# Projection block: a deeper weight staging buffer, a new load order on the sync queue, and the per-head squares moved from the vector to the scalar engine

A Trainium2 kernel in raw Bass, reviewed for correctness before it was run.

## The reference

~~~python
import math
import jax
import jax.numpy as jnp
from jax import lax
import numpy as np
D_MODEL = 1024
BATCH = 1
SEQ = 256
DEPTH = 2
DEC_BATCH = 1
DEC_SEQ = 1024
PAST_LEN = 256
GRID_W = 64
HEAD_DIM = 64
A_HEADS = 8
A_KV_HEADS = 2
A_GROUP = A_HEADS // A_KV_HEADS
A_WIDTH = A_HEADS * HEAD_DIM
B_HEADS = 4
B_QK_DIM = 32
B_V_DIM = 64
B_WIDTH = B_HEADS * B_V_DIM
C_HEADS = 4
C_DK = 32
C_DV = 64
C_WIDTH = C_HEADS * C_DV
GATE_RANK = 16
GLA_TAU = 16.0
CHUNK = 64
D_MIX = A_WIDTH + B_WIDTH + C_WIDTH
Q_BLOCK = 128
ROPE_THETA = 10000.0
EPS = 1e-6
IN_SIZES = (A_WIDTH, A_KV_HEADS * HEAD_DIM, A_KV_HEADS * HEAD_DIM,
            B_HEADS * 2 * B_QK_DIM, B_HEADS * 2 * B_QK_DIM, B_WIDTH,
            C_HEADS * C_DK, C_HEADS * C_DK, C_WIDTH, 2 * GATE_RANK, D_MIX)
IN_WIDTH = sum(IN_SIZES)
kernel_name = 'hybrid_diffusion_parallel_heads_step'
def rms_norm(x, g):
    xf = x.astype(jnp.float32)
    y = xf * lax.rsqrt(jnp.mean(xf * xf, axis=-1, keepdims=True) + EPS)
    return (y * g.astype(jnp.float32)).astype(x.dtype)
def split_heads(t, n_heads):
    b, l, _ = t.shape
    return t.reshape(b, l, n_heads, -1).transpose(0, 2, 1, 3)
def merge_heads(t):
    b, n, l, d = t.shape
    return t.transpose(0, 2, 1, 3).reshape(b, l, n * d)
def rope_1d(x, pos):
    half = x.shape[-1] // 2
    freq = ROPE_THETA ** (-jnp.arange(half, dtype=jnp.float32) / half)
    ang = pos.astype(jnp.float32)[:, None] * freq[None, :]
    cos, sin = jnp.cos(ang), jnp.sin(ang)
    xf = x.astype(jnp.float32)
    x1, x2 = xf[..., :half], xf[..., half:]
    return jnp.concatenate([x1 * cos - x2 * sin, x2 * cos + x1 * sin], axis=-1)
def rope_2d(x, pos_row, pos_col):
    d = x.shape[-1] // 2
    return jnp.concatenate([rope_1d(x[..., :d], pos_row), rope_1d(x[..., d:], pos_col)], axis=-1).astype(x.dtype)
def sweep_query_blocks(attend, q):
    lead = q.shape[:-2]
    lq, d = q.shape[-2], q.shape[-1]
    nb = lq // Q_BLOCK
    qb = jnp.moveaxis(q.reshape(*lead, nb, Q_BLOCK, d), -3, 0)
    ob = lax.map(attend, qb)
    return jnp.moveaxis(ob, 0, -3).reshape(*lead, lq, ob.shape[-1])
def gqa_attention(q, k, v):
    scale = q.shape[-1] ** -0.5
    def attend(qb):
        s = jnp.einsum('bkgqd,bksd->bkgqs', qb, k).astype(jnp.float32) * scale
        p = jax.nn.softmax(s, axis=-1).astype(v.dtype)
        return jnp.einsum('bkgqs,bksd->bkgqd', p, v)
    return sweep_query_blocks(attend, q)
def diff_attention(q, k, v, lam):
    scale = B_QK_DIM ** -0.5
    k1, k2 = k[..., :B_QK_DIM], k[..., B_QK_DIM:]
    lam32 = lam.astype(jnp.float32)
    def attend(qb):
        s1 = jnp.einsum('bhqd,bhsd->bhqs', qb[..., :B_QK_DIM], k1).astype(jnp.float32) * scale
        s2 = jnp.einsum('bhqd,bhsd->bhqs', qb[..., B_QK_DIM:], k2).astype(jnp.float32) * scale
        a = jax.nn.softmax(s1, axis=-1) - lam32 * jax.nn.softmax(s2, axis=-1)
        return jnp.einsum('bhqs,bhsd->bhqd', a.astype(v.dtype), v)
    return sweep_query_blocks(attend, q)
def gla_scan(q, k, v, g, s0):
    b, h, l, _ = q.shape
    n = l // CHUNK
    def to_chunks(t):
        return jnp.moveaxis(t.reshape(b, h, n, CHUNK, t.shape[-1]), 2, 0)
    mask = jnp.tril(jnp.ones((CHUNK, CHUNK), dtype=bool))
    def step(s, inp):
        qc, kc, vc, gc = inp
        cum = jnp.cumsum(gc, axis=-2)
        q_t = qc * jnp.exp(cum)
        k_t = kc * jnp.exp(-cum)
        a = jnp.where(mask, jnp.einsum('bhid,bhjd->bhij', q_t, k_t), 0.0)
        o = jnp.einsum('bhid,bhde->bhie', q_t, s) + jnp.einsum('bhij,bhje->bhie', a, vc)
        last = cum[..., -1:, :]
        s_new = jnp.exp(last)[..., 0, :, None] * s + jnp.einsum('bhjd,bhje->bhde', kc * jnp.exp(last - cum), vc)
        return s_new, o
    s_fin, o = lax.scan(step, s0, (to_chunks(q), to_chunks(k), to_chunks(v), to_chunks(g)))
    o = jnp.moveaxis(o, 0, 2).reshape(b, h, l, v.shape[-1])
    return o, s_fin
def gla_bidirectional(q, k, v, g_f, g_b, s_f0, s_b0):
    o_f, s_f = gla_scan(q, k, v, g_f, s_f0)
    flip = lambda t: jnp.flip(t, axis=2)
    o_b, s_b = gla_scan(flip(q), flip(k), flip(v), flip(g_b), s_b0)
    return o_f + flip(o_b), s_f, s_b
def trunk_layer(x, mod, lp, lam, lam_init, pos, ctx):
    (g_pre, g_post, w_in, w_out, a_q_gain, a_k_gain, b_out_gain,
     c_w_f, c_b_f, c_w_b, c_b_b, c_out_gain) = lp
    bsz, l, _ = x.shape
    f32 = jnp.float32
    shift, scale, gate = jnp.split(mod, 3, axis=-1)
    h = rms_norm(x, g_pre) * (1.0 + scale[:, None, :]) + shift[:, None, :]
    z = h @ w_in
    (a_q, a_k, a_v, b_q, b_k, b_v, c_q, c_k, c_v, c_lr, u) = jnp.split(
        z, np.cumsum(IN_SIZES)[:-1].tolist(), axis=-1)
    a_q = rms_norm(split_heads(a_q, A_HEADS), a_q_gain)
    a_k = rms_norm(split_heads(a_k, A_KV_HEADS), a_k_gain)
    a_v = split_heads(a_v, A_KV_HEADS)
    b_q = split_heads(b_q, B_HEADS)
    b_k = split_heads(b_k, B_HEADS)
    b_v = split_heads(b_v, B_HEADS)
    c_q = split_heads(c_q, C_HEADS).astype(f32) * (C_DK ** -0.5)
    c_k = split_heads(c_k, C_HEADS).astype(f32)
    c_v = split_heads(c_v, C_HEADS).astype(f32)
    g_f = split_heads(jax.nn.log_sigmoid((c_lr[..., :GATE_RANK] @ c_w_f + c_b_f).astype(f32)) / GLA_TAU, C_HEADS)
    g_b = split_heads(jax.nn.log_sigmoid((c_lr[..., GATE_RANK:] @ c_w_b + c_b_b).astype(f32)) / GLA_TAU, C_HEADS)
    if ctx is None:
        a_k_all, a_v_all, b_k_all, b_v_all = a_k, a_v, b_k, b_v
        s_f0 = jnp.zeros((bsz, C_HEADS, C_DK, C_DV), f32)
        s_b0 = jnp.zeros((bsz, C_HEADS, C_DK, C_DV), f32)
    else:
        pos_row, pos_col = pos
        ck_a, cv_a, ck_b, cv_b, cs_f, cs_b = ctx
        a_q = rope_2d(a_q, pos_row, pos_col)
        a_k = rope_2d(a_k, pos_row, pos_col)
        b_q = jnp.concatenate([rope_2d(b_q[..., :B_QK_DIM], pos_row, pos_col),
                               rope_2d(b_q[..., B_QK_DIM:], pos_row, pos_col)], axis=-1)
        b_k = jnp.concatenate([rope_2d(b_k[..., :B_QK_DIM], pos_row, pos_col),
                               rope_2d(b_k[..., B_QK_DIM:], pos_row, pos_col)], axis=-1)
        a_k_all = jnp.concatenate([ck_a.astype(a_k.dtype), a_k], axis=2)
        a_v_all = jnp.concatenate([cv_a.astype(a_v.dtype), a_v], axis=2)
        b_k_all = jnp.concatenate([ck_b.astype(b_k.dtype), b_k], axis=2)
        b_v_all = jnp.concatenate([cv_b.astype(b_v.dtype), b_v], axis=2)
        s_f0 = cs_f.astype(f32)
        s_b0 = cs_b.astype(f32)
    o_a = gqa_attention(a_q.reshape(bsz, A_KV_HEADS, A_GROUP, l, HEAD_DIM), a_k_all, a_v_all)
    o_a = o_a.reshape(bsz, A_HEADS, l, HEAD_DIM)
    o_b = rms_norm(diff_attention(b_q, b_k_all, b_v_all, lam), b_out_gain) * (1.0 - lam_init)
    o_c, s_f, s_b = gla_bidirectional(c_q, c_k, c_v, g_f, g_b, s_f0, s_b0)
    o_c = rms_norm(o_c.astype(x.dtype), c_out_gain)
    mixed = jnp.concatenate([merge_heads(o_a), merge_heads(o_b), merge_heads(o_c)], axis=-1) * jax.nn.silu(u)
    y = mixed @ w_out
    x_new = x + gate[:, None, :] * rms_norm(y, g_post)
    if ctx is None:
        return x_new, (a_k, a_v, b_k, b_v, s_f.astype(x.dtype), s_b.astype(x.dtype))
    return x_new, None
def setup_inputs(seed: int = 0) -> dict:
    key = jax.random.key(seed)
    ks = jax.random.split(key, 28)
    f32 = jnp.float32
    def nrm(k, shape, s):
        return jax.random.normal(k, shape, f32) * s
    return {
        'x_prompt': nrm(ks[0], (BATCH, SEQ, D_MODEL), 1.0),
        'x_sample': nrm(ks[1], (DEC_BATCH, DEC_SEQ, D_MODEL), 1.0),
        'c': nrm(ks[2], (DEC_BATCH, D_MODEL), 1.0),
        'cache_a_k': nrm(ks[3], (DEC_BATCH, DEPTH, A_KV_HEADS, PAST_LEN, HEAD_DIM), 1.0),
        'cache_a_v': nrm(ks[4], (DEC_BATCH, DEPTH, A_KV_HEADS, PAST_LEN, HEAD_DIM), 1.0),
        'cache_b_k': nrm(ks[5], (DEC_BATCH, DEPTH, B_HEADS, PAST_LEN, 2 * B_QK_DIM), 1.0),
        'cache_b_v': nrm(ks[6], (DEC_BATCH, DEPTH, B_HEADS, PAST_LEN, B_V_DIM), 1.0),
        'state_c_fwd': nrm(ks[7], (DEC_BATCH, DEPTH, C_HEADS, C_DK, C_DV), 1.0),
        'state_c_bwd': nrm(ks[8], (DEC_BATCH, DEPTH, C_HEADS, C_DK, C_DV), 1.0),
        'c_ctx': nrm(ks[9], (D_MODEL,), 1.0),
        'w_mod': nrm(ks[10], (DEPTH, D_MODEL, 3 * D_MODEL), D_MODEL ** -0.5),
        'b_mod': nrm(ks[11], (DEPTH, 3 * D_MODEL), 0.02),
        'g_pre': 1.0 + nrm(ks[12], (DEPTH, D_MODEL), 0.02),
        'g_post': 1.0 + nrm(ks[13], (DEPTH, D_MODEL), 0.02),
        'w_in': nrm(ks[14], (DEPTH, D_MODEL, IN_WIDTH), D_MODEL ** -0.5),
        'w_out': nrm(ks[15], (DEPTH, D_MIX, D_MODEL), D_MIX ** -0.5),
        'a_q_gain': 1.0 + nrm(ks[16], (DEPTH, HEAD_DIM), 0.02),
        'a_k_gain': 1.0 + nrm(ks[17], (DEPTH, HEAD_DIM), 0.02),
        'b_lambda_q1': nrm(ks[18], (DEPTH, B_QK_DIM), 0.1),
        'b_lambda_k1': nrm(ks[19], (DEPTH, B_QK_DIM), 0.1),
        'b_lambda_q2': nrm(ks[20], (DEPTH, B_QK_DIM), 0.1),
        'b_lambda_k2': nrm(ks[21], (DEPTH, B_QK_DIM), 0.1),
        'b_out_gain': 1.0 + nrm(ks[22], (DEPTH, B_V_DIM), 0.02),
        'c_gate_w_fwd': nrm(ks[23], (DEPTH, GATE_RANK, C_HEADS * C_DK), GATE_RANK ** -0.5),
        'c_gate_b_fwd': nrm(ks[24], (DEPTH, C_HEADS * C_DK), 0.02),
        'c_gate_w_bwd': nrm(ks[25], (DEPTH, GATE_RANK, C_HEADS * C_DK), GATE_RANK ** -0.5),
        'c_gate_b_bwd': nrm(ks[26], (DEPTH, C_HEADS * C_DK), 0.02),
        'c_out_gain': 1.0 + nrm(ks[27], (DEPTH, C_DV), 0.02),
    }
def reference(x_prompt, x_sample, c, cache_a_k, cache_a_v, cache_b_k, cache_b_v, state_c_fwd, state_c_bwd,
              c_ctx, w_mod, b_mod, g_pre, g_post, w_in, w_out, a_q_gain, a_k_gain,
              b_lambda_q1, b_lambda_k1, b_lambda_q2, b_lambda_k2, b_out_gain,
              c_gate_w_fwd, c_gate_b_fwd, c_gate_w_bwd, c_gate_b_bwd, c_out_gain):
    rows = x_sample.shape[1] // GRID_W
    t = jnp.arange(rows * GRID_W)
    pos = (t // GRID_W, t % GRID_W)
    lam_base = (jnp.exp(jnp.sum(b_lambda_q1.astype(jnp.float32) * b_lambda_k1.astype(jnp.float32), axis=-1))
                - jnp.exp(jnp.sum(b_lambda_q2.astype(jnp.float32) * b_lambda_k2.astype(jnp.float32), axis=-1)))
    y_p, y_s = x_prompt, x_sample
    ctx_layers = []
    for l in range(DEPTH):
        lam_init = 0.8 - 0.6 * math.exp(-0.3 * l)
        lam = lam_base[l] + lam_init
        lp = (g_pre[l], g_post[l], w_in[l], w_out[l], a_q_gain[l], a_k_gain[l], b_out_gain[l],
              c_gate_w_fwd[l], c_gate_b_fwd[l], c_gate_w_bwd[l], c_gate_b_bwd[l], c_out_gain[l])
        mod_ctx = (jax.nn.silu(c_ctx) @ w_mod[l] + b_mod[l])[None, :]
        mod_lat = jax.nn.silu(c) @ w_mod[l] + b_mod[l]
        y_p, ctx_l = trunk_layer(y_p, mod_ctx, lp, lam, lam_init, None, None)
        ctx_cache = (cache_a_k[:, l], cache_a_v[:, l], cache_b_k[:, l], cache_b_v[:, l],
                     state_c_fwd[:, l], state_c_bwd[:, l])
        y_s, _ = trunk_layer(y_s, mod_lat, lp, lam, lam_init, pos, ctx_cache)
        ctx_layers.append(ctx_l)
    new_a_k, new_a_v, new_b_k, new_b_v, new_state_c_fwd, new_state_c_bwd = [
        jnp.stack(ts, axis=1) for ts in zip(*ctx_layers)]
    return (y_p, y_s, new_a_k, new_a_v, new_b_k, new_b_v, new_state_c_fwd, new_state_c_bwd)
_drawn_inputs = setup_inputs
def setup_inputs(seed=0):
    import zlib
    import numpy as np
    out = dict(_drawn_inputs(seed))
    spreads = {}
    factors = {'cache_a_k': 3.579,
     'cache_a_v': 3.151,
     'state_c_fwd': 8.0,
     'state_c_bwd': 8.0,
     'g_post': 3.526,
     'a_q_gain': 8.0,
     'a_k_gain': 2.898,
     'b_lambda_q2': 3.294,
     'b_lambda_k2': 7.119,
     'b_out_gain': 6.753,
     'c_gate_b_fwd': 4.521,
     'c_gate_b_bwd': 5.058,
     'c_out_gain': 6.157}
    for name, (base, spread) in spreads.items():
        noise = np.random.default_rng([zlib.crc32(name.encode()), seed]).standard_normal(out[name].shape)
        drawn = base * np.exp(spread * noise) if base else spread * noise
        out[name] = jnp.asarray(drawn.astype(out[name].dtype))
    for name, factor in factors.items():
        out[name] = (out[name] * factor).astype(out[name].dtype)
    return out
~~~

## The kernel before

This version passed the check below.

Parts that the change does not touch are left out, as marked.

~~~python
from contextlib import ExitStack
import concourse.bass as bass
from concourse import mybir
F32 = mybir.dt.float32
F32R = mybir.dt.float32r
ACT = mybir.ActivationFunctionType
ALU = mybir.AluOpType
AX_X = mybir.AxisListType.X
P = 128
D_MODEL = 1024
DEPTH = 2
SEQ, DEC_SEQ, PAST = 256, 1024, 256
GRID_W = 64
HEAD_DIM = 64
A_HEADS, A_KV = 8, 2
B_HEADS, B_QK, B_V = 4, 32, 64
C_HEADS, C_DK, C_DV = 4, 32, 64
RANK, TAU = 16, 16.0
EPS = 1e-6
ROPE_THETA = 10000.0
KD = D_MODEL // P
TS = DEC_SEQ // P
TP = SEQ // P
T = TS + TP
TOK = T * P
NB = 512
Z_COLS = 3 * NB
C_COL0 = Z_COLS
LR_COL0 = C_COL0 + NB
U_COL0 = LR_COL0 + 2 * RANK
IN_WIDTH = U_COL0 + D_MODEL
BLOCKS = [("z", 2 * NB, NB), ("z", 0, NB), ("z", NB, NB), ("c", C_COL0, NB), ("lr", LR_COL0, P),
          ("u", U_COL0, NB), ("u", U_COL0 + NB, NB)]
Z_BLOCKS = 3
RING = 12
STAGES = 3
def tile_rows(t):
    return slice(t * P, (t + 1) * P)
class Chain:
    def __init__(self, eng, sem):
        self.eng, self.sem, self.n = eng, sem, 0
    def __call__(self, ins):
        self.n += 1
        ins.then_inc(self.sem, 1)
        self.eng.wait_ge(self.sem, self.n)
class ProjectionFront:
    def __init__(self, nc, ctx, l, io, per, s):
        self.l, self.io, self.per, self.s = l, io, per, s
        self.stage = ctx.enter_context(nc.sbuf_tensor("w_stage", [P, STAGES, NB], F32))
        self.xs = ctx.enter_context(nc.sbuf_tensor("x_tiles", [P, 2, D_MODEL], F32))
        self.xn = ctx.enter_context(nc.sbuf_tensor("x_normed", [P, D_MODEL], F32))
        self.ss = ctx.enter_context(nc.sbuf_tensor("x_stats", [P, 3, T], F32))
        self.tp = [ctx.enter_context(nc.psum_tensor(f"h_tr{i}", [P, KD, P], F32)) for i in range(2)]
    def load_x(self, sp, t):
        s, io = self.s, self.io
        if t >= 2:
            sp.wait_ge(s["p_xn"], t - 1)
        new, old, r = ((io["y_sample"], io["x_sample"], t * P) if t < TS
                       else (io["y_prompt"], io["x_prompt"], (t - TS) * P))
        with sp.If(self.l < 1):
            sp.dma_start(self.xs[:, t % 2, :], old[r:r + P, :]).then_inc(s[f"p_x{t % 2}"], 16)
        with sp.Else():
            sp.dma_start(self.xs[:, t % 2, :], new[r:r + P, :]).then_inc(s[f"p_x{t % 2}"], 16)
    def load_w(self, sp, first, end):
        s = self.s
        for n in range(first, min(end, KD * len(BLOCKS))):
            (_, c0, cols), k = BLOCKS[n // KD], n % KD
            if n >= STAGES:
                sp.wait_ge(s["p_wlo"], n - STAGES + 1)
            sp.dma_start(self.stage[:, n % STAGES, 0:cols],
                         self.io["w_in"][bass.ds(self.l, 1), k * P:(k + 1) * P, c0:c0 + cols].rearrange("a p n -> (a p) n")
                         ).then_inc(s[f"p_w{n % STAGES}"], 16)
    def square(self, act, t):
        s, ss = self.s, self.ss
        act.wait_ge(s[f"p_x{t % 2}"], 16 * (t // 2 + 1))
        if t:
            act.wait_ge(s["p_turned"], t)
        act.activation(self.xn[:, :], self.xs[:, t % 2, :], ACT.Square, accum_out=ss[:, 0, t:t + 1]).then_inc(s["p_sq"], 1)
        act.wait_ge(s["p_sq"], t + 1)
        act.activation(ss[:, 1, t:t + 1], ss[:, 0, t:t + 1], ACT.Sqrt, bias=self.per["eps"][:, :],
                       scale=1.0 / D_MODEL).then_inc(s["p_std"], 1)
    def norm_x(self, dve, t):
        s, ss = self.s, self.ss
        dve.wait_ge(s["p_std"], t + 1)
        dve.reciprocal(ss[:, 2, t:t + 1], ss[:, 1, t:t + 1]).then_inc(s["p_rstd"], 1)
        dve.wait_ge(s["p_rstd"], t + 1)
        dve.tensor_scalar(self.xn[:, :], self.xs[:, t % 2, :], ss[:, 2, t:t + 1], None, ALU.mult).then_inc(s["p_xn"], 1)
    def turn(self, pe, t):
        s = self.s
        pe.wait_ge(s["p_xn"], t + 1)
        if t >= 2:
            pe.wait_ge(s["p_h32"], t - 1)
        for k in range(KD):
            mm = pe.transpose(self.tp[t % 2][:, k, :], self.xn[:, k * P:(k + 1) * P], self.per["ident"][:, :])
        mm.then_inc(s["p_turned"], 1)
def modulation_block(nc, l, io, per, f, s):
    NT = 3 * KD
    WST, KH = 4, KD // 2
    CH = 3 * D_MODEL // NB
    MB = NB // P
    with ExitStack() as ctx:
        def sb(name, shape, dt=F32):
            return ctx.enter_context(nc.sbuf_tensor(name, shape, dt))
        wst = sb("mod_w", [P, WST, KH, NB])
        w_hi = sb("mod_w_hi", [P, 2, KH, NB], F32R)
        w_lo = sb("mod_w_lo", [P, 2, KH, NB], F32R)
        cond = sb("mod_cond", [P, KD, P], F32R)
        parts = sb("mod_parts", [2 * 2, CH, NB])
        rows = sb("mod_rows", [NT + 2 * KD, P])
        lams = sb("mod_lams", [P, 4, B_QK])
        prod = sb("mod_prod", [P, 2, B_QK])
        dots = sb("mod_dots", [P, 2])
        lam_c = sb("mod_lam_c", [P, 2])
        mod = sb("mod_cols", [P, 2, NT])
        one_scale = sb("mod_one_scale", [P, 2, KD])
        bcols = sb("mod_bcols", [P, NT + 2 * KD])
        acc = [ctx.enter_context(nc.psum_tensor(f"mod_acc{i}", [P, NB], F32)) for i in range(2)]
        tr = ctx.enter_context(nc.psum_tensor("mod_tr", [P, NB], F32))
        col = ctx.enter_context(nc.psum_tensor("mod_col", [P, NT, 4], F32))
        block = ctx.enter_context(nc.Block())
        def layer(ap):
            return ap[bass.ds(l, 1)]
        @block.sync
        def _(sp):
            def load_w(i):
                c, k0 = i // 2, (i % 2) * KH
                if i >= WST:
# ... lines 128 to 130 left out
            for i in range(WST):
                load_w(i)
            sp.dma_start(rows[0:NT, :], layer(io["b_mod"]).rearrange("a (m p) -> (a m) p", p=P)).then_inc(s["m_small"], 16)
            sp.dma_start(rows[NT:NT + KD, :], layer(io["g_pre"]).rearrange("a (m p) -> (a m) p", p=P)).then_inc(s["m_small"], 16)
# ... lines 135 to 140 left out
            C = C_HEADS * C_DK
# ... lines 142 to 146 left out
            for i in range(WST, 2 * CH):
                load_w(i)
            f.load_x(sp, 0)
            f.load_x(sp, 1)
            f.load_w(sp, 0, STAGES)
        @block.tensor
        def _(pe):
# ... lines 154 to 159 left out
            for i in range(2 * CH):
# ... lines 161 to 164 left out
                for kk in range(KH):
                    for q, w in enumerate((w_hi, w_lo)):
                        mm = pe.matmul(acc[c % 2][:, :], cond[:, (i % 2) * KH + kk, :], w[:, i % 2, kk, :],
                                       start=(i % 2 == 0 and kk == 0 and q == 0), stop=(i % 2 == 1 and kk == KH - 1 and q == 1))
                mm.then_inc(s["m_used"], 1)
# ... lines 170 to 176 left out
        def _(act):
# ... lines 178 to 184 left out
            for c in range(CH):
# ... lines 186 to 189 left out
                act.wait_ge(s["m_used"], 2 * c + 2)
                act.copy(parts[:, c, :], acc[c % 2][0:4, :]).then_inc(s["m_evac"], 1)
                if c + 1 < CH:
                    hi(2 * c + 3)
# ... lines 194 to 202 left out
            for i in range(2 * CH):
                dve.wait_ge(s["m_hi"], i + 1)
                dve.tensor_tensor(w_lo[:, i % 2, :, :], wst[:, i % WST, :, :], w_hi[:, i % 2, :, :].bitcast(F32),
                                  ALU.subtract).then_inc(s["m_lo"], 1)
            f.norm_x(dve, 0)
            dve.wait_ge(s["m_small"], 16 * 16)
            do(dve.tensor_tensor(prod[:, :, :], lams[:, 0:4:2, :], lams[:, 1:4:2, :], ALU.mult))
            dve.tensor_reduce(dots[:, :], prod[:, :, :], AX_X, ALU.add).then_inc(s["m_dot"], 2)
            dve.wait_ge(s["m_exp"], 1)
            do(dve.tensor_tensor(per["neg_lam"][:, :], dots[:, 1:2], dots[:, 0:1], ALU.subtract))
            do(dve.tensor_tensor(per["neg_lam"][:, :], per["neg_lam"][:, :], lam_c[:, 0:1], ALU.subtract))
            do(dve.tensor_scalar(per["gains"][:, 2, :], per["gains"][:, 2, :], lam_c[:, 1:2], None, ALU.mult))
            dve.wait_ge(s["m_tr"], 1)
            do(dve.tensor_copy(bcols[:, :], tr[:, 0:NT + 2 * KD]))
            dve.wait_ge(s["m_turned"], CH)
            for g in range(2):
                do(dve.tensor_tensor(mod[:, g, :], col[:, :, g], bcols[:, 0:NT], ALU.add))
                do(dve.tensor_tensor(mod[:, g, :], mod[:, g, :], col[:, :, 2 + g], ALU.add))
                do(dve.tensor_copy(per["h_shift"][:, g, :], mod[:, g, 0:KD]))
                do(dve.tensor_scalar(one_scale[:, g, :], mod[:, g, KD:2 * KD], 1.0, None, ALU.add))
                do(dve.tensor_tensor(per["h_scale"][:, g, :], one_scale[:, g, :], bcols[:, NT:NT + KD], ALU.mult))
                do(dve.tensor_tensor(per["post"][:, g, :], mod[:, g, 2 * KD:], bcols[:, NT + KD:], ALU.mult))
            f.norm_x(dve, 1)
def projection_block(nc, l, io, per, f, s):
    with ExitStack() as ctx:
        def sb(name, shape, dt=F32):
            return ctx.enter_context(nc.sbuf_tensor(name, shape, dt))
        h_hi = sb("h_hi", [P, KD, TOK], F32R)
        h_lo = sb("h_lo", [P, KD, TOK], F32R)
        w_hi = sb("w_hi", [P, RING, NB], F32R)
        w_lo = sb("w_lo", [P, RING, NB], F32R)
        stage, tp = f.stage, f.tp
        h32 = sb("h32", [P, KD, P])
        zt = sb("z_raw", [P, 3, NB])
        zo = sb("z_out", [P, 3, NB])
        tm = sb("z_tmp", [P, 3, NB])
        hst = sb("head_stats", [P, 2, 3, A_HEADS])
        zp = [ctx.enter_context(nc.psum_tensor(f"z_acc{i}", [P, NB], F32)) for i in range(4)]
        block = ctx.enter_context(nc.Block())
        Zs, Us = io["Zs"], io["Us"]
        NW = KD * len(BLOCKS)
        def group(t):
            return 0 if t < TS else 1
        uses = []
        for b, (kind, _, _) in enumerate(BLOCKS):
            if kind in ("z", "u"):
                uses += [(b, kind, t) for t in range(T)]
            elif kind == "c":
                uses += [(b, f"cT{m}", tb) for m in range(2) for tb in range(3)] + [(b, "cv", t) for t in range(T)]
            else:
                uses += [(b, "lr", tb) for tb in range(3)]
        first_use = {b: min(i for i, u in enumerate(uses) if u[0] == b) for b in range(len(BLOCKS))}
        last_use = {b: max(i for i, u in enumerate(uses) if u[0] == b) for b in range(len(BLOCKS))}
        U_USE0 = first_use[len(BLOCKS) - 2]
        def new_stores(slot, i):
            return sum(2 for j in range(slot, i, 3) if j % T >= TS and BLOCKS[j // T][1] > 0)
        def tok_block(tb):
            return slice(tb * NB, min((tb + 1) * NB, TOK))
        def free_ring(eng, n):
            b, k = divmod(n - RING, KD)
            if k < KD - 1:
                eng.wait_ge(s["p_wfree"], b * (KD - 1) + k + 1)
            else:
                eng.wait_ge(s["p_acc"], last_use[b] + 1)
        @block.sync
        def _(sp):
            def store_z(b, t):
                i = b * T + t
                sp.wait_ge(s["p_zo"], i + 1)
                c0 = BLOCKS[b][1]
                sp.dma_start(Zs[tile_rows(t), c0:c0 + NB], zo[:, i % 3, :]).then_inc(s[f"p_out{i % 3}"], 16)
                if t >= TS:
                    rows = slice((t - TS) * P, (t - TS + 1) * P)
                    outs = {0: (), NB: (("new_a_k", 0, A_KV), ("new_a_v", A_KV * HEAD_DIM, A_KV)),
                            2 * NB: (("new_b_k", 0, B_HEADS), ("new_b_v", B_HEADS * B_V, B_HEADS))}[c0]
                    for name, c, heads in outs:
                        dst = io[name][bass.ds(l, 1), :, rows, :].rearrange("a h t d -> t (a h) d")
                        sp.dma_start(dst, zo[:, i % 3, c:c + heads * HEAD_DIM].rearrange("t (h d) -> t h d", h=heads)
                                     ).then_inc(s[f"p_new{i % 3}"], 16)
            def store_u(b, t):
                j = (b - len(BLOCKS) + 2) * T + t
                i = Z_BLOCKS * T + j
                sp.wait_ge(s["p_ev"], U_USE0 + j + 1)
                c0 = BLOCKS[b][1] - U_COL0
                sp.dma_start(Us[tile_rows(t), c0:c0 + NB], zo[:, i % 3, :]).then_inc(s[f"p_out{i % 3}"], 16)
            ahead = 4 + STAGES
            f.load_x(sp, 2)
            f.load_w(sp, STAGES, KD)
            f.load_x(sp, 3)
            for b, (kind, _, _) in enumerate(BLOCKS):
                f.load_w(sp, (b + 1) * KD, (b + 1) * KD + ahead)
                for t in range(T):
                    if b == 0 and t + 4 < T:
                        f.load_x(sp, t + 4)
                    if t == T - 2:
                        f.load_w(sp, (b + 1) * KD + ahead, (b + 2) * KD)
                    if kind == "z":
                        store_z(b, t)
                    elif kind == "u":
                        store_u(b, t)
            n = Z_BLOCKS * T + 2 * T
            for i in range(3):
                sp.wait_ge(s[f"p_out{i}"], 16 * len(range(i, n, 3)))
                sp.wait_ge(s[f"p_new{i}"], 16 * new_stores(i, Z_BLOCKS * T))
        @block.tensor
        def _(pe):
            def product(i, acc, lhs, rhs, b, w_first):
                if i >= 4:
                    pe.wait_ge(s["p_ev"], i - 3)
                last = i == last_use[b]
                for k in range(KD):
                    n = b * KD + k
                    slot = n % RING
                    if i == first_use[b]:
                        pe.wait_ge(s["p_wlo"], n + 1)
                    parts = ((h_hi, w_hi), (h_hi, w_lo), (h_lo, w_hi))
                    for q, (hh, ww) in enumerate(parts):
                        w_ap, h_ap = ww[:, slot, rhs if not w_first else lhs], hh[:, k, lhs if not w_first else rhs]
                        mm = pe.matmul(acc, w_ap if w_first else h_ap, h_ap if w_first else w_ap,
                                       start=(k == 0 and q == 0), stop=(k == KD - 1 and q == 2))
                        if last and q == 2 and k < KD - 1:
                            mm.then_inc(s["p_wfree"], 1)
                if last:
                    mm.then_inc(s["p_acc"], 1)
                else:
                    mm.then_inc(s["p_acc"], 1)
            f.turn(pe, 1)
            for i, (b, what, j) in enumerate(uses):
                acc = zp[i % 4]
                if b == 0:
                    pe.wait_ge(s["p_h"], j + 1)
                if what in ("z", "u"):
                    product(i, acc[:, :], tile_rows(j), slice(0, NB), b, False)
                elif what == "cv":
                    product(i, acc[:, 0:2 * P], tile_rows(j), slice(2 * P, 4 * P), b, False)
                else:
                    m = 0 if what == "lr" else int(what[2])
                    tb = tok_block(j)
                    product(i, acc[:, 0:tb.stop - tb.start], slice(m * P, (m + 1) * P), tb, b, True)
                if b == 0 and j + 2 < T:
                    f.turn(pe, j + 2)
        @block.scalar
        def _(act):
            def hi_h(t):
                act.wait_ge(s["p_h32"], t + 1)
                act.copy(h_hi[:, :, tile_rows(t)], h32[:, :, :]).then_inc(s["p_hhi"], 1)
            def hi_w(n):
                cols = BLOCKS[n // KD][2]
                act.wait_ge(s[f"p_w{n % STAGES}"], 16 * (n // STAGES + 1))
                if n >= RING:
                    free_ring(act, n)
                act.copy(w_hi[:, n % RING, 0:cols], stage[:, n % STAGES, 0:cols]).then_inc(s["p_whi"], 1)
            def evacuate(i):
                b, what, j = uses[i]
                act.wait_ge(s["p_acc"], i + 1)
                acc = zp[i % 4]
                if what == "z":
                    if i >= 3:
                        act.wait_ge(s["p_zo"], i - 2)
                    act.copy(zt[:, i % 3, :], acc[:, :]).then_inc(s["p_ev"], 1)
                elif what == "u":
                    q = Z_BLOCKS * T + i - U_USE0
                    act.wait_ge(s[f"p_out{q % 3}"], 16 * len(range(q % 3, q, 3)))
                    act.activation(zo[:, q % 3, :], acc[:, :], ACT.Silu).then_inc(s["p_ev"], 1)
                elif what == "cv":
                    act.copy(per["cv"][:, j, :], acc[:, 0:2 * P]).then_inc(s["p_ev"], 1)
                else:
                    tb = tok_block(j)
                    rows = 2 * RANK if what == "lr" else P
                    dst = per["lrT"] if what == "lr" else per["cqT"] if what == "cT0" else per["ckT"]
                    act.copy(dst[0:rows, tb], acc[0:rows, 0:tb.stop - tb.start]).then_inc(s["p_ev"], 1)
            def head_std(i):
                if BLOCKS[i // T][1] > NB:
                    return
                heads = A_HEADS if BLOCKS[i // T][1] == 0 else A_KV
                n = i - T + 1
                act.wait_ge(s["p_hss"], n)
                act.activation(hst[:, i % 2, 1, 0:heads], hst[:, i % 2, 0, 0:heads], ACT.Sqrt, bias=per["eps"][:, :],
                               scale=1.0 / HEAD_DIM).then_inc(s["p_hstd"], 1)
            for n in range(STAGES):
                hi_w(n)
            hi_h(0)
            hi_w(3)
            hi_w(4)
            hi_h(1)
            f.square(act, 2)
            for n in range(5, KD):
                hi_w(n)
            for i, (b, what, j) in enumerate(uses):
                if i == last_use[b] and b + 1 < len(BLOCKS):
                    for k in range(4, KD):
                        hi_w((b + 1) * KD + k)
                evacuate(i)
                if 0 < i <= Z_BLOCKS * T:
                    head_std(i - 1)
                if b == 0 and j + 2 < T:
                    hi_h(j + 2)
                    if j + 3 < T:
                        f.square(act, j + 3)
                if i == first_use[b] and b + 1 < len(BLOCKS):
                    for k in range(4):
                        hi_w((b + 1) * KD + k)
        @block.gpsimd
        def _(pool):
            for n in range(NW):
                cols = BLOCKS[n // KD][2]
                pool.wait_ge(s["p_whi"], n + 1)
                pool.tensor_tensor(w_lo[:, n % RING, 0:cols], stage[:, n % STAGES, 0:cols],
                                   w_hi[:, n % RING, 0:cols].bitcast(F32), ALU.subtract).then_inc(s["p_wlo"], 1)
        @block.vector
        def _(dve):
            do = Chain(dve, s["p_dve"])
            def affine(t):
                g = group(t)
                dve.wait_ge(s["p_turned"], t + 1)
                if t:
                    dve.wait_ge(s["p_h"], t)
                for k in range(KD):
                    ins = dve.tensor_scalar(h32[:, k, :], tp[t % 2][:, k, :], per["h_scale"][:, g, k:k + 1],
                                            per["h_shift"][:, g, k:k + 1], ALU.mult, ALU.add)
                ins.then_inc(s["p_h32"], 1)
            def lo_h(t):
                dve.wait_ge(s["p_hhi"], t + 1)
                dve.tensor_tensor(h_lo[:, :, tile_rows(t)], h32[:, :, :], h_hi[:, :, tile_rows(t)].bitcast(F32),
                                  ALU.subtract).then_inc(s["p_h"], 1)
            def heads_view(ap, heads):
                return ap.rearrange("p (h d) -> p h d", h=heads)
            def rope(dst, src, t, heads, half, cos, sin, tmp):
                d = heads_view(dst, heads)
                x = heads_view(src, heads)
                w = dst.shape[1] // heads
                c = cos[:, t, :].unsqueeze(1).broadcast_to([P, heads, w])
                do(dve.tensor_tensor(d, x, c, ALU.mult))
                x4 = src.rearrange("p (h g e f) -> p h g e f", h=heads, e=2, f=half)
                t4 = tmp.rearrange("p (h g e f) -> p h g e f", h=heads, e=2, f=half)
                s3 = sin[:, t, :].rearrange("p (g e f) -> p g e f", e=2, f=half)
                g = w // (2 * half)
                for e in range(2):
                    sn = s3[:, :, e, :].unsqueeze(1).broadcast_to([P, heads, g, half])
                    do(dve.tensor_tensor(t4[:, :, :, e, :], x4[:, :, :, 1 - e, :], sn, ALU.mult))
                return dve.tensor_tensor(dst, dst, tmp, ALU.add)
            def head_sums(i):
                c0 = BLOCKS[i // T][1]
                if c0 > NB:
                    return
                heads = A_HEADS if c0 == 0 else A_KV
                dve.wait_ge(s["p_ev"], i + 1)
                w = heads * HEAD_DIM
                do(dve.tensor_tensor(tm[:, 0, 0:w], zt[:, i % 3, 0:w], zt[:, i % 3, 0:w], ALU.mult))
                dve.tensor_reduce(hst[:, i % 2, 0, 0:heads], heads_view(tm[:, 0, 0:w], heads), AX_X,
                                  ALU.add).then_inc(s["p_hss"], 1)
            def finish_tile(i):
                b, t = divmod(i, T)
                c0 = BLOCKS[b][1]
                z, o = zt[:, i % 3, :], zo[:, i % 3, :]
                dve.wait_ge(s["p_ev"], i + 1)
                if i >= 3:
                    dve.wait_ge(s[f"p_out{i % 3}"], 16 * (i // 3))
                    if new_stores(i % 3, i):
                        dve.wait_ge(s[f"p_new{i % 3}"], 16 * new_stores(i % 3, i))
                if c0 <= NB:
                    heads = A_HEADS if c0 == 0 else A_KV
                    w = heads * HEAD_DIM
                    dve.wait_ge(s["p_hstd"], i - T + 1)
                    do(dve.reciprocal(hst[:, i % 2, 2, 0:heads], hst[:, i % 2, 1, 0:heads]))
                    zv = heads_view(z[:, 0:w], heads)
                    do(dve.tensor_tensor(heads_view(tm[:, 1, 0:w], heads), zv,
                                         hst[:, i % 2, 2, 0:heads].unsqueeze(2).broadcast_to([P, heads, HEAD_DIM]), ALU.mult))
                    gain = per["gains"][:, 0 if c0 == 0 else 1, :].unsqueeze(1).broadcast_to([P, heads, HEAD_DIM])
                    if t < TS:
                        do(dve.tensor_tensor(heads_view(tm[:, 2, 0:w], heads), heads_view(tm[:, 1, 0:w], heads), gain, ALU.mult))
                        last = rope(o[:, 0:w], tm[:, 2, 0:w], t, heads, 16, per["cosA"], per["sinA"], tm[:, 1, 0:w])
                    else:
                        last = dve.tensor_tensor(heads_view(o[:, 0:w], heads), heads_view(tm[:, 1, 0:w], heads), gain, ALU.mult)
                    if c0 == NB:
                        do(last)
                        do(dve.tensor_copy(o[:, P:2 * P], z[:, P:2 * P]))
                        if t < TS:
                            last = rope(o[:, 2 * P:NB], z[:, 2 * P:NB], t, 2 * B_HEADS, 8, per["cosB"], per["sinB"], tm[:, 1, 0:2 * P])
                        else:
                            last = dve.tensor_copy(o[:, 2 * P:NB], z[:, 2 * P:NB])
                else:
                    do(dve.tensor_copy(o[:, 2 * P:NB], z[:, 2 * P:NB]))
                    if t < TS:
                        last = rope(o[:, 0:2 * P], z[:, 0:2 * P], t, 2 * B_HEADS, 8, per["cosB"], per["sinB"], tm[:, 1, 0:2 * P])
                    else:
                        last = dve.tensor_copy(o[:, 0:2 * P], z[:, 0:2 * P])
                last.then_inc(s["p_zo"], 1)
            affine(0)
            lo_h(0)
            affine(1)
            lo_h(1)
            f.norm_x(dve, 2)
            for i, (b, what, j) in enumerate(uses):
                if b == 0 and j + 2 < T:
                    affine(j + 2)
                    lo_h(j + 2)
                    if j + 3 < T:
                        f.norm_x(dve, j + 3)
                if i < Z_BLOCKS * T:
                    head_sums(i)
                if 0 < i <= Z_BLOCKS * T:
                    finish_tile(i - 1)
CHUNK = 64
NC_S, NC_P = DEC_SEQ // CHUNK, SEQ // CHUNK
S_SLOTS = NC_S + 1 + NC_P + 1
def gla_block(nc, l, io, per, mid, att, s):
    CD, CV = C_HEADS * C_DK, C_HEADS * C_DV
    with ExitStack() as ctx:
        def sb(name, shape, dt=F32):
            return ctx.enter_context(nc.sbuf_tensor(name, shape, dt))
        def ps(name):
            return ctx.enter_context(nc.psum_tensor(name, [P, NB], F32))
        oa2 = mid["oa"][:, :, :].rearrange("p t c -> p (t c)").rearrange("p (x t c) -> p x t c", x=2, t=T)
        ob2 = mid["ob"][:, :, :, :].rearrange("p a t c -> p (a t c)").rearrange("p (x t c) -> p x t c", x=2, t=T)
        gate, soft = oa2[:, 0, :, :], oa2[:, 1, :, :]
        qt, oi = ob2[:, 0, :, :].rearrange("p t (d i) -> p t d i", d=2), ob2[:, 1, :, :]
        st = sb("states", [P, 2, S_SLOTS, CV])
        el = sb("exp_last", [P, T, 2, 2])
        lc = sb("last_cum", [P, 2, 2, 2])
        ex = sb("exps", [P, 2, 3, 2, P])
        kt = sb("k_scaled", [P, 2, 2, 2, P])
        qbd = sb("q_blockdiag", [P, 2, 2, C_HEADS, P])
        am = sb("a_masked", [P, 2, 2, C_HEADS, P])
        k2t = sb("k_by_token", [P, 2, 2, P])
        cum_ps = [ps("cum0"), ps("cum1")]
        at_ps = [ps("at0"), ps("at1")]
        tr_ps, o_ps = ps("gla_tr"), ps("gla_o")
        ds_ps = [ps("ds0"), ps("ds1")]
        block = ctx.enter_context(nc.Block())
        oc = mid["oc"]
        def slot0(t):
            return 0 if t < TS else NC_S + 1
        def step_of(d, t, c):
# ... lines 537 to 748 left out
KT = (PAST + DEC_SEQ + SEQ) // P
KT_S = (PAST + DEC_SEQ) // P
KEYS = KT * P
ATT_STEPS = KT_S + 1
PREP = 30
PREP_AT = (3, 3, 4, 4, 4, 3, 3, 3, 3, 0, 0)
PREP_Q, PREP_MAX, PREP_LAST = 3, 6, 27
HALF = 5
QK_W = {"A": HEAD_DIM, "B": B_QK}
SPLIT_CHAIN = {"A": 4, "B": 5}
def attention_front(nc, ctx):
    def sb(name, shape, dt=F32):
        return ctx.enter_context(nc.sbuf_tensor(name, shape, dt))
# ... lines 762 to 768 left out
def load_part(sp, s, l, io, u, dst, h, what, sem):
    w = HEAD_DIM if what == "v" else QK_W[u]
    if u == "A":
        kv = h // (A_HEADS // A_KV)
        c = {"q": h * HEAD_DIM, "k": A_HEADS * HEAD_DIM + kv * HEAD_DIM,
             "v": (A_HEADS + A_KV) * HEAD_DIM + kv * HEAD_DIM}[what]
    else:
        base, nb = (A_HEADS + 2 * A_KV) * HEAD_DIM, B_HEADS * 2 * B_QK
        c = {"q": base + h * B_QK, "k": base + nb + h * B_QK, "v": base + 2 * nb + (h // 2) * B_V}[what]
    src = io["Zs"][:, bass.ds(c, w)].rearrange("(t p) d -> p t d", p=P)
    first = 0 if what == "q" else PAST // P
    sp.dma_start(dst[:, first:, 0:w], src).then_inc(s[sem], 16)
    if what != "q":
        cache = io[f"cache_{u.lower()}_{what}"]
        head = h // (A_HEADS // A_KV) if u == "A" else h // 2
        c0 = (h % 2) * B_QK if (u == "B" and what == "k") else 0
        src = cache[bass.ds(l, 1), bass.ds(head, 1), :, bass.ds(c0, w)].rearrange("a b (t p) d -> p (a b t) d", p=P)
# ... lines 786 to 815 left out
def attention_block(nc, l, io, per, mid, att, s):
    A, B = "A", "B"
    W = {A: HEAD_DIM, B: B_QK}
    KR = {A: P, B: 3 * B_QK + 2}
    SCALE = {A: float(HEAD_DIM) ** -0.5, B: float(B_QK) ** -0.5}
    with ExitStack() as ctx:
        def sb(name, shape, dt=F32):
            return ctx.enter_context(nc.sbuf_tensor(name, shape, dt))
# ... lines 824 to 834 left out
        sc = [ctx.enter_context(nc.psum_tensor(f"scores{i}", [P, 2, NB], F32)) for i in range(2)]
        ob = ctx.enter_context(nc.psum_tensor("att_out", [P, 2, NB], F32))
        wk = [ctx.enter_context(nc.psum_tensor(f"work{i}", [P, NB], F32)) for i in range(2)]
        block = ctx.enter_context(nc.Block())
        m_cols = {A: qst2[:, :, HEAD_DIM:HEAD_DIM + 2], B: qst[B][:, :, 3 * B_QK:KR[B]]}
        TURNS = A_HEADS
# ... lines 841 to 1086 left out
def output_block(nc, l, io, per, mid, s):
    BV = B_HEADS * B_V
    AW = A_HEADS * HEAD_DIM
    with ExitStack() as ctx:
        def sb(name, shape, dt=F32):
            return ctx.enter_context(nc.sbuf_tensor(name, shape, dt))
# ... lines 1093 to 1108 left out
        tp = [ctx.enter_context(nc.psum_tensor(f"m_tr{i}", [P, KD, P], F32)) for i in range(2)]
        yp = [ctx.enter_context(nc.psum_tensor(f"y_acc{i}", [P, D_MODEL], F32)) for i in range(2)]
# ... lines 1111 to 1178 left out
        def _(act):
# ... lines 1180 to 1205 left out
            for t in range(T):
# ... lines 1207 to 1209 left out
                if t >= 2:
                    act.wait_ge(s[f"o_st{t % 2}"], 16 * (t // 2))
                act.activation(yt[:, t % 2, :], yp[t % 2][:, :], ACT.Square, accum_out=yst[:, 0, t:t + 1]).then_inc(s["o_sq"], 1)
                act.wait_ge(s["o_sq"], t + 1)
                act.activation(yst[:, 1, t:t + 1], yst[:, 0, t:t + 1], ACT.Sqrt, bias=per["eps"][:, :],
# ... lines 1215 to 1284 left out
def prologue_block(nc, io, per, s):
    with ExitStack() as ctx:
        crow = ctx.enter_context(nc.sbuf_tensor("cond_rows", [2 * KD, P], F32))
        tr = ctx.enter_context(nc.psum_tensor("cond_tr", [P, NB], F32))
# ... lines 1289 to 1319 left out
SEMS = (["c_load", "c_set", "c_tr", "c_silu"]
        + ["m_small", "m_used", "m_tr", "m_dot", "m_exp", "m_dve"] + ["m_hi", "m_lo", "m_evac", "m_turned", "m_cond"] + [f"m_w{i}" for i in range(4)]
        + ["p_x0", "p_x1", "p_xn", "p_wlo", "p_whi", "p_zo", "p_ev", "p_turned", "p_h32", "p_hhi", "p_h", "p_acc", "p_wfree",
           "p_sq", "p_std", "p_hss", "p_hstd", "p_rstd", "p_dve"]
        + ["g_zero", "g_st0", "g_chain", "g_new", "g_min", "g_pre", "g_gate", "g_exp", "g_cum", "g_mul", "g_k2t", "g_tr", "g_am",
           "g_at", "g_dsm", "g_ds", "g_oi", "g_o", "g_oc", "g_inter", "g_act", "g_abs", "g_ln", "g_css", "g_cstd", "g_dve", "g_norm", "g_qbd", "g_qt", "g_bwd"]
        + ["a_ones", "a_rawA", "a_rawB", "a_vA", "a_vB", "a_splitA", "a_splitB", "a_pv", "a_pool", "a_work", "a_wkdve", "a_wkact",
           "a_nm", "a_exp", "a_scores", "a_out", "a_own", "a_rs"]
        + ["o_mix", "o_su0", "o_su1", "o_y", "o_x0", "o_x1", "o_st0", "o_st1", "o_wlo", "o_w0", "o_w1", "o_diag", "o_gp", "o_mlo",
           "o_turned", "o_gpcopy", "o_y1", "o_acc", "o_bss", "o_bstd", "o_mhi", "o_whi", "o_sq", "o_std", "o_dve"]
        + [f"p_w{i}" for i in range(STAGES)] + [f"p_out{i}" for i in range(3)] + [f"p_new{i}" for i in range(3)])
def program(nc, io):
    with ExitStack() as ctx:
        def sb(name, shape, dt=F32):
            return ctx.enter_context(nc.sbuf_tensor(name, shape, dt))
        s = {n: ctx.enter_context(nc.semaphore(n)) for n in SEMS}
# ... lines 1336 to 1345 left out
        io["Zs"] = nc.dram_tensor("z_scratch", [TOK, Z_COLS], F32).ap()
        io["Us"] = nc.dram_tensor("u_scratch", [TOK, D_MODEL], F32).ap()
        prologue_block(nc, io, per, s)
        with nc.Fori(0, DEPTH) as l:
# ... lines 1350 to 1353 left out
            with ExitStack() as branch:
                mid = {n: branch.enter_context(nc.sbuf_tensor(n, shape, F32)) for n, shape in (
                    ("oa", [P, T, A_HEADS * HEAD_DIM]), ("ob", [P, 2 * B_HEADS, T, B_V]), ("oc", [P, T, C_HEADS * C_DV]))}
                with ExitStack() as front:
                    att = attention_front(nc, front)
# ... lines 1359 to 1362 left out
_OUTS = {"y_prompt": (1, SEQ, D_MODEL), "y_sample": (1, DEC_SEQ, D_MODEL),
         "new_a_k": (1, DEPTH, A_KV, SEQ, HEAD_DIM), "new_a_v": (1, DEPTH, A_KV, SEQ, HEAD_DIM),
         "new_b_k": (1, DEPTH, B_HEADS, SEQ, 2 * B_QK), "new_b_v": (1, DEPTH, B_HEADS, SEQ, B_V),
         "new_state_c_fwd": (1, DEPTH, C_HEADS, C_DK, C_DV), "new_state_c_bwd": (1, DEPTH, C_HEADS, C_DK, C_DV)}
# ... lines 1367 to 1386 left out
def kernel(**inputs):
# ... lines 1388 to 1392 left out
    for name, a in {**inputs, **shape_constants()}.items():
        a = np.ascontiguousarray(a)
        arrays[f"in_{name}"] = a
        io[name] = nc.dram_tensor(f"in_{name}", a.shape, mybir.dt.from_np(a.dtype), kind="ExternalInput").ap()
    for name, shape in _OUTS.items():
        io[name] = nc.dram_tensor(f"out_{name}", shape, F32, kind="ExternalOutput").ap()
# ... lines 1399 to 1407 left out
~~~

## The change

The change gives the streamed `w_in` chunks a fourth staging slot and issues each next block's eight loads in one run near the start of the current block, so weights arrive earlier. It also takes the squaring for the q/k head norms off the vector engine. The scalar engine now squares straight from the PSUM accumulator into `tm[:, 0]` before it copies the tile to `zt`, and the vector engine only reduces.

~~~diff
--- before.py
+++ after.py
@@ -32,9 +32,9 @@
 BLOCKS = [("z", 2 * NB, NB), ("z", 0, NB), ("z", NB, NB), ("c", C_COL0, NB), ("lr", LR_COL0, P),
           ("u", U_COL0, NB), ("u", U_COL0 + NB, NB)]
 Z_BLOCKS = 3
 RING = 12
-STAGES = 3
+STAGES = 4
 def tile_rows(t):
     return slice(t * P, (t + 1) * P)
 class Chain:
     def __init__(self, eng, sem):
@@ -284,19 +284,17 @@
                 i = Z_BLOCKS * T + j
                 sp.wait_ge(s["p_ev"], U_USE0 + j + 1)
                 c0 = BLOCKS[b][1] - U_COL0
                 sp.dma_start(Us[tile_rows(t), c0:c0 + NB], zo[:, i % 3, :]).then_inc(s[f"p_out{i % 3}"], 16)
-            ahead = 4 + STAGES
             f.load_x(sp, 2)
             f.load_w(sp, STAGES, KD)
             f.load_x(sp, 3)
             for b, (kind, _, _) in enumerate(BLOCKS):
-                f.load_w(sp, (b + 1) * KD, (b + 1) * KD + ahead)
                 for t in range(T):
                     if b == 0 and t + 4 < T:
                         f.load_x(sp, t + 4)
-                    if t == T - 2:
-                        f.load_w(sp, (b + 1) * KD + ahead, (b + 2) * KD)
+                    if t == (2 if b == 0 else 0):
+                        f.load_w(sp, (b + 1) * KD, (b + 2) * KD)
                     if kind == "z":
                         store_z(b, t)
                     elif kind == "u":
                         store_u(b, t)
@@ -358,8 +356,13 @@
                 acc = zp[i % 4]
                 if what == "z":
                     if i >= 3:
                         act.wait_ge(s["p_zo"], i - 2)
+                    if BLOCKS[b][1] <= NB:
+                        w = (A_HEADS if BLOCKS[b][1] == 0 else A_KV) * HEAD_DIM
+                        if i > T:
+                            act.wait_ge(s["p_hss"], i - T)
+                        act.activation(tm[:, 0, 0:w], acc[:, 0:w], ACT.Square)
                     act.copy(zt[:, i % 3, :], acc[:, :]).then_inc(s["p_ev"], 1)
                 elif what == "u":
                     q = Z_BLOCKS * T + i - U_USE0
                     act.wait_ge(s[f"p_out{q % 3}"], 16 * len(range(q % 3, q, 3)))
@@ -447,9 +450,8 @@
                     return
                 heads = A_HEADS if c0 == 0 else A_KV
                 dve.wait_ge(s["p_ev"], i + 1)
                 w = heads * HEAD_DIM
-                do(dve.tensor_tensor(tm[:, 0, 0:w], zt[:, i % 3, 0:w], zt[:, i % 3, 0:w], ALU.mult))
                 dve.tensor_reduce(hst[:, i % 2, 0, 0:heads], heads_view(tm[:, 0, 0:w], heads), AX_X,
                                   ALU.add).then_inc(s["p_hss"], 1)
             def finish_tile(i):
                 b, t = divmod(i, T)
~~~

## The check

The check is the build for the chip, then a run in the instruction-level simulator with its race detector on. The run must end, and the outputs must be finite and agree with the reference within bounds. The ways it can end:

A. it passes
B. a data race: two accesses to the same memory (SBUF, PSUM or DRAM) that nothing orders, a PSUM bank conflict among them
C. a semaphore race: a wait that different increments can meet, or an increment or clear that is not ordered with a wait and can change what the wait sees
D. deadlock or hang: instructions wait on each other for ever, whether the build finds the cycle, the simulator stops, or the run times out
E. NaN or inf turns up in an output or on the way
F. wrong values: finite, but they differ from the reference by more than the check allows
G. a read of memory that was never written or still holds another tile's data, or an access out of bounds
H. the build refuses the kernel: no space, an operand or instruction that the hardware rules do not allow, or a check of the builder such as low-precision accumulation
I. the chip stops the program with an error

## The review, before the run

**Weight split in the scalar prelude (least trust).** `STAGES` is now 4, but the prelude did not follow. `for n in range(STAGES): hi_w(n)` now runs n = 0, 1, 2, 3. Then come `hi_h(0)`, `hi_w(3)`, `hi_w(4)`, so chunk 3 is split twice.

- Each call ends in `.then_inc(s["p_whi"], 1)`. After the second `hi_w(3)`, `p_whi` is 5 although only chunks 0..3 exist.
- Pool runs chunk 3 on `pool.wait_ge(s["p_whi"], n + 1)`, that is 4, which the first `hi_w(3)` meets. The second one rewrites `w_hi[:, 3, :]`, which Pool's subtract reads.
- Nothing takes ACT past Pool here. `hi_w` waits only for `p_w3` at 16, and `free_ring` starts at n = 12. `hi_h(0)` waits only for the vector engine. ACT write against Pool read is unordered.
- From then on Pool is one chunk early. Chunk 4 needs `p_whi >= 5`, met before `hi_w(4)` writes slot 4. Chunk 5 needs 6, met by `hi_w(4)`, while ACT still has `hi_h(1)` and `f.square(act, 2)` to do before `hi_w(5)`. Pool can really read slot 5 before it is written.
- `stage` suffers too. Load 7 refills `stage[:, 3]` after `p_wlo >= 4`, which does not cover the second read by `hi_w(3)`.

**Sync order in block 0.** This is a second, independent fault.

- At `i == first_use[0]`, ACT runs `hi_w(8)` after `evacuate(0)`. It waits for `p_w0` at 16·(8//4+1) = 48, so load 8 must have landed.
- Load 8 is now issued under `if t == (2 if b == 0 else 0)`, behind `store_z(0, 1)`, which waits `p_zo >= 2`.
- That needs `finish_tile(1)`, which waits `p_ev >= 2` from `evacuate(1)`. ACT reaches `evacuate(1)` only after `hi_w(8..11)`.
- ACT waits on sync, sync on DVE, and DVE on ACT, so the run cannot end. The old code issued loads 8..14 before the first store. Only 0..3 (modulation block) and 4..7 are issued earlier now.

**Which comes first.** The first unordered accesses on `w_hi` lie in the prelude, on chunks 3 to 5. The cycle closes later, at chunk 8, after tile 0 is evacuated. A race detector that stops at the access reports the race first. One that reports only at the end would leave the hang to show.

**Squares on ACT.** These look sound.
- `tm[:, 0]` is written by Square and read by `tensor_reduce` after `dve.wait_ge(s["p_ev"], i + 1)`. The copy that increments `p_ev` follows Square on the same in-order engine, the pattern the vector loop in `affine` already relies on.
- Reuse: Square i waits `p_hss >= i - T`, and `head_sums(i-1)` brings `p_hss` to exactly i − T. At i = T there is no earlier user.
- `rope` and `finish_tile` use only `tm[:, 1]` and `tm[:, 2]`.
- The p_hss wait adds no cycle: `head_sums(i-1)` needs `evacuate(i-1)` and `head_std(i-3)`, both earlier on ACT.
- Square of the fp32 accumulator equals the old product of the copied value.

**Semaphores.** `SEMS` builds `p_w{i}` from `STAGES`, so all four exist. Loads use `n % STAGES` and waits `n // STAGES + 1`, which agree. `p_whi` has one incrementing engine, so the miscount shows as misordered data rather than competing increments.

**Space.** Projection buffers are 153,792 bytes per partition and the front about 20.6 KB, 2 KiB more than before. The visible persistent tiles add some 33 KB. The Trainium skill's SBUF page gives about 208 KiB usable; this is tight but probably fits. PSUM stays at eight banks.

Chances: A 1%, B 60%, C 3%, D 24%, E 2%, F 1%, G 5%, H 4%, I 0%.

Forecast: B

## The result

The version failed with a data race.

~~~text
RaceCondition: Single-core race (core 0)
WRITE(w_hi) without proper synchronization with prior op READ(w_hi) which is Pool instruction #9, but this WRITE is only synchronized with Pool instructions through #4.
Prior Instruction I-3440 :  PL TensorTensor wait:S[p_whi]>=4 out=[dt.float32r@w_lo_set+1536:[[6144, 128], [1, 512]]] in=[dt.float32@w_stage_set+1536:[[2048, 128], [1, 512]], dt.float32@w_hi_set+1536:[[6144, 128], [1, 512]]] op=AluOpType.subtract  update:S[p_wlo]++1
Current Instruction I-2960 : ACT TensorCopy wait:S[p_w3]>=16 out=[dt.float32r@w_hi_set+1536:[[6144, 128], [1, 512]]] in=[dt.float32@w_stage_set+1536:[[2048, 128], [1, 512]]]  update:S[p_whi]++1
~~~

## The repair

A later version passed the same check. Against the failing version:

~~~diff
--- before.py
+++ after.py
@@ -286,20 +286,22 @@
                 c0 = BLOCKS[b][1] - U_COL0
                 sp.dma_start(Us[tile_rows(t), c0:c0 + NB], zo[:, i % 3, :]).then_inc(s[f"p_out{i % 3}"], 16)
             f.load_x(sp, 2)
             f.load_w(sp, STAGES, KD)
             f.load_x(sp, 3)
             for b, (kind, _, _) in enumerate(BLOCKS):
                 for t in range(T):
                     if b == 0 and t + 4 < T:
                         f.load_x(sp, t + 4)
-                    if t == (2 if b == 0 else 0):
-                        f.load_w(sp, (b + 1) * KD, (b + 2) * KD)
+                    if t == 0:
+                        f.load_w(sp, (b + 1) * KD, (b + 1) * KD + (KD if b else STAGES))
+                    elif b == 0 and t == T - 4:
+                        f.load_w(sp, KD + STAGES, 2 * KD)
                     if kind == "z":
                         store_z(b, t)
                     elif kind == "u":
                         store_u(b, t)
             n = Z_BLOCKS * T + 2 * T
             for i in range(3):
                 sp.wait_ge(s[f"p_out{i}"], 16 * len(range(i, n, 3)))
                 sp.wait_ge(s[f"p_new{i}"], 16 * new_stores(i, Z_BLOCKS * T))
         @block.tensor
@@ -379,19 +381,18 @@
                     return
                 heads = A_HEADS if BLOCKS[i // T][1] == 0 else A_KV
                 n = i - T + 1
                 act.wait_ge(s["p_hss"], n)
                 act.activation(hst[:, i % 2, 1, 0:heads], hst[:, i % 2, 0, 0:heads], ACT.Sqrt, bias=per["eps"][:, :],
                                scale=1.0 / HEAD_DIM).then_inc(s["p_hstd"], 1)
             for n in range(STAGES):
                 hi_w(n)
             hi_h(0)
-            hi_w(3)
             hi_w(4)
             hi_h(1)
             f.square(act, 2)
             for n in range(5, KD):
                 hi_w(n)
             for i, (b, what, j) in enumerate(uses):
                 if i == last_use[b] and b + 1 < len(BLOCKS):
                     for k in range(4, KD):
                         hi_w((b + 1) * KD + k)
~~~

## Which parts matter

Each of these was run through the same check:

- only the part of the repair at lines 295 to 296 (from `if t == (2 if b == 0 else 0):`) of the failing version: failed with a data race, as before
- only the part of the repair at lines 388 to 388 (from `hi_w(3)`) of the failing version: deadlocked ("DeadlockException: Deadlock detected! / simulate(): machine quiescent with 31 timeline(s) still parked — deadlock: /   core 0 I-1184: parked on SemWait { wait: SyncWait { sync_type: semaphore, id: 121, ant_name: Some("p_xn"), wait_mode: sem_ge_imm, wait_value: Some(5), wait_reg: None }, receive_overhead_ns: 12 }")

## Why

The reported race comes from the scalar engine's prelude. With `STAGES = 3`, `for n in range(STAGES): hi_w(n)` split chunks 0 to 2, and the explicit `hi_w(3)` after `hi_h(0)` split chunk 3. With `STAGES = 4` the loop already covers chunk 3, and the explicit call was left in place, so chunk 3 is split twice.

The addresses and waits in the message identify the chunk. Both instructions touch `w_hi_set+1536`, and 1536 is 3 × `NB`, which is slot 3. The Pool `TensorTensor` waits `p_whi >= 4`, which is the wait for n = 3, and the first `hi_w(3)` satisfies it. The ACT copy waits `p_w3>=16`. Both calls carry that same wait, and the first call has already met it. So the copy that writes after the Pool read must be the second call. Between the two calls stands only `hi_h(0)`, which waits for the vector engine's `p_h32`, and `free_ring` is not reached for n below 12. Nothing orders the rewrite after Pool's subtract. What Pool instructions #4 and #9 are counted from is not shown.

By the code, the extra increment also leaves `p_whi` one ahead, so Pool may start a later chunk before its copy. Load 7 may also refill `stage[:, 3]` before the second copy reads it. Neither effect was reported.

Deleting `hi_w(3)` cures this fault. It makes one write and one increment per chunk, so `p_whi >= n + 1` again means that chunk n is written. The run with only this deletion got past the race and deadlocked.

That deadlock is a second, independent fault. In trip i = 0 the scalar engine runs `hi_h(2)`, then `hi_w(8)`, which needs load 8. Its `hi_h(3)` comes later, in trip i = 1. On the sync queue load 8 stands at `t == 2`, behind `store_z(0, 0)`, which waits `p_zo >= 1`. On the vector engine, trip i = 1 runs `lo_h(3)`, then `norm_x(4)`, then `finish_tile(0)`, which gives that `p_zo`. `lo_h(3)` waits `p_hhi >= 4`, which comes from `hi_h(3)`.

So the scalar engine waits for sync, sync for the vector engine, and the vector engine for the scalar engine. `norm_x(4)` would bring `p_xn` to 5. The printed wait, `p_xn` at 5, fits the tensor engine in `turn(4)` after its third product. The sync queue's own wait of that value, in `load_x(sp, 6)`, lies behind stores it cannot pass. The message does not name the engine.

The new load order issues loads 8 to 11 at `t == 0`, before the first store, so `hi_w(8)` to `hi_w(11)` can run. Loads 12 to 15 follow at `T - 4`, which is t = 6. The scalar engine needs them only at `last_use[0]`, i = 9. This removes the cycle.

Both parts are needed. The load order alone still raced, the deletion alone deadlocked, and the two together passed. `STAGES = 4`, the ACT `Square` into `tm[:, 0]` and the `p_hss` wait stayed in the passing version, so none of them fails by itself; the race needs `STAGES = 4` together with the leftover `hi_w(3)`.

## On a chip

By the code it would also do harm on a chip, since the Trainium skill's architecture page calls unsynchronised concurrent access to the same memory a real hazard. The second copy may put a refilled `stage` slot into `w_hi[:, 3, :]`, and the early `p_whi` may let Pool read an unwritten slot, while the sync-order cycle would in any case hang the run. None of this was run on a chip.

## The review in hindsight

The forecast and the cause were right. The deciding step was to expand `range(STAGES)` with the new value and set it against the explicit `hi_w(3)`. The review then showed that `hi_h(0)` and `p_w3` put no Pool completion between the two copies. Slot 3 of `w_hi` is the location the tool reported.

The review also found the second fault, and the deletion-only run confirmed a deadlock. The cycle it gave, through `store_z(0, 1)` and `evacuate(1)`, is a true one by the code. The queue stops one store earlier still, at `store_z(0, 0)`: `finish_tile(0)` runs only in the vector engine's trip i = 1, behind `lo_h(3)`, whose `hi_h(3)` the stuck scalar engine never reaches. The order of calls at the top of the vector loop shows this.

## What to carry to other kernels

When a depth constant changes, expand every loop and hand-written call that enumerates the same items. A prelude that was exact for the old depth may process an item twice and put a counting semaphore one ahead. When loads move past stores on one queue, check that each load the consumer needs next is issued before any store that depends, through other engines, on what that consumer does after that load. The first fault reported can hide a second: here each half of the repair alone still failed.
